# A change to a kernel

A Trainium2 kernel in raw Bass. Each change is traced through the code before it is run; then its result is given, and at the end why.

## The inputs

From the reference program:

~~~python
D_MODEL = 1024
BATCH = 1
SEQ = 256
DEPTH = 1
GRID_W = 64
CTX_LEN = 256
NORM_EPS = 1e-6
ROPE_BASE = 10000.0
MASK_VALUE = -1e30
DA_HEADS = 4
DA_HEAD_DIM = 64
Q_BLOCK = 128
WA_HEADS = 8
WA_KV_HEADS = 2
WA_GROUP = WA_HEADS // WA_KV_HEADS
WA_HEAD_DIM = 64
WINDOW = 128
BAND_BLOCK = WINDOW
QA_COLS = DA_HEADS * 2 * DA_HEAD_DIM
KA_COLS = DA_HEADS * 2 * DA_HEAD_DIM
VA_COLS = DA_HEADS * 2 * DA_HEAD_DIM
QB_COLS = WA_HEADS * WA_HEAD_DIM
KB_COLS = WA_KV_HEADS * WA_HEAD_DIM
VB_COLS = WA_KV_HEADS * WA_HEAD_DIM
IN_COLS = QA_COLS + KA_COLS + VA_COLS + QB_COLS + KB_COLS + VB_COLS
SPLIT_POINTS = [QA_COLS, QA_COLS + KA_COLS, QA_COLS + KA_COLS + VA_COLS,
                QA_COLS + KA_COLS + VA_COLS + QB_COLS,
                QA_COLS + KA_COLS + VA_COLS + QB_COLS + KB_COLS]
DA_OUT = DA_HEADS * 2 * DA_HEAD_DIM
WA_OUT = WA_HEADS * WA_HEAD_DIM
MIX_WIDTH = DA_OUT + WA_OUT
N_EXPERTS = 32
TOP_K = 4
D_EXPERT = 1024
SWIGLU_LIMIT = 7.0
MOBA_HEADS = 8
def setup_inputs(seed=0):
    out = dict(first_inputs(seed))
    for name, value in second_inputs(seed + 1).items():
        if name != "x":
            out[name + "_2"] = value
    return out
def setup_inputs(seed=0):
    import zlib
    import numpy as np
    out = dict(_drawn_inputs(seed))
    spreads = {}
    factors = {'norm1_g': 2.961,
     'lam_k1': 8.0,
     'lam_q2': 8.0,
     'sink': 64.0,
     'b_router': 3.815,
     'b_gate_up': 8.0,
     'b_down': 22.104,
     'norm_mem_2': 3.091,
     'ffn_conv_b_2': 3.446,
     'subln_g': 3.0,
     'swa_sinks_2': 4.478}
    for name, (base, spread) in spreads.items():
        noise = np.random.default_rng([zlib.crc32(name.encode()), seed]).standard_normal(out[name].shape)
        drawn = base * np.exp(spread * noise) if base else spread * noise
        out[name] = __import__('jax').numpy.asarray(drawn.astype(out[name].dtype))
    for name, factor in factors.items():
        out[name] = (out[name] * factor).astype(out[name].dtype)
    return out
~~~

## The kernel

This version passes the check below. Parts that the changes do not touch are left out, as marked.

~~~python
from contextlib import ExitStack
import numpy as np
import concourse.bass as bass
from concourse import mybir
F32 = mybir.dt.float32
F32R = mybir.dt.float32r
I32 = mybir.dt.int32
U32 = mybir.dt.uint32
ALU = mybir.AluOpType
ACT = mybir.ActivationFunctionType
AX = mybir.AxisListType
P = 128
D = 1024
KC = D // P
T = 256
TT = T // P
# ... lines 17 to 20 left out
MEM_SCALE = P ** -0.5
MASKED = -1e30
LAM_INIT = 0.2
N_EXPERTS = 32
TOP_K = 4
SLOTS = 64
ROUNDS_MORE = T // SLOTS - 1
D_EXPERT = 1024
FFN = 2816
FC = FFN // P
SWIGLU_LIMIT = 7.0
SWIGLU_ALPHA = 1.702
NUM_BUCKETS = 32
RING = 6
# ... lines 35 to 45 stand in the diff
         ("conv_w", 132), ("conv_b", 44), ("cvec", 16), ("w_router", 256), ("lam", 256), ("sink", 8),
         ("swa_sink", 8), ("b_router", 32)]
SMALL_AT = {}
SMALL_N = 0
for _name, _width in SMALL:
    SMALL_AT[_name] = (SMALL_N, _width)
    SMALL_N += _width
AT_X = 0
AT_HX = 2048
AT_YT = 6144
# ... lines 56 to 61 left out
AT_XG, AT_SGT, AT_S, AT_SG, AT_SEL = 6144, 7168, 7424, 7680, 7936
AT_KME, AT_VME, AT_BIAS, AT_BGU, AT_BDN = 4096, 5120, 10240, 13312, 15360
AT_G, AT_LIN, AT_SIGM, AT_U, AT_A, AT_AT, AT_Y = 16384, 16896, 17408, 17920, 18432, 18944, 19456
# ... lines 65 to 69 left out
AT_GMB, AT_GSW, AT_GME = 8192, 22272, 4096
# ... lines 71 to 100 left out
def build(nc, io, out):
    ctx = ExitStack()
    with ctx:
# ... lines 104 to 107 left out
        with nc.sbuf_tensor("ring", [P, RING, SLOT], F32) as ring:
            pass
        with nc.sbuf_tensor("ring_r", [P, RING, SLOT], F32R) as ring_r:
# ... lines 111 to 114 left out
        with nc.sbuf_tensor("arena", [P, ARENA], F32) as arena:
            pass
        with nc.sbuf_tensor("arena_r", [P, ARENA], F32R) as arena_r:
# ... lines 118 to 153 left out
        ps = ctx.enter_context(nc.psum_tensor("ps", [P, 8, 512], F32))
        bias_rows = nc.dram_tensor("bias_rows", [16, 512], F32)
        def col(name):
            at, width = SMALL_AT[name]
# ... lines 158 to 168 left out
        def slot(index, a):
            return ring[:, index, :].rearrange("p (a n) -> p a n", a=a)
        ident = col("ident")
# ... lines 172 to 190 left out
        xg, sgt, s_hot = buf(AT_XG, KC, 2 * SLOTS), buf(AT_SGT, T), buf(AT_S, TT, 2, SLOTS)
        sg_hot, esel = buf(AT_SG, TT, 2 * SLOTS), buf(AT_SEL, SLOTS)
        memT, bias = buf(AT_MEM, KC, T), buf(AT_BIAS, 8, 384)
        b_gu, b_dn = buf(AT_BGU, 2 * D_EXPERT), buf(AT_BDN, D)
        g_e, lin_e, sig_e, u_e, a_e = (buf(x, 512) for x in (AT_G, AT_LIN, AT_SIGM, AT_U, AT_A))
        aT_e, y_e = buf(AT_AT, 4, P), buf(AT_Y, 512)
# ... lines 197 to 205 left out
        gate = [buf(AT_GMB, KC, T), buf(AT_GSW, KC, T), buf(AT_GME, KC, T)]
# ... lines 207 to 216 left out
        slot_full = [sem(f"slot_full{i}") for i in range(RING)]
        ada_mm, moe_units, more_units = sem("ada_mm"), sem("moe_units"), sem("more_units")
# ... lines 219 to 256 left out
        class MoeSems:
            def __init__(self, pre):
                self.gather_mm, self.x_ready = sem(pre + "gather_mm"), sem(pre + "x_ready")
                self.s_ready, self.sel_ready = sem(pre + "s_ready"), sem(pre + "sel_ready")
                self.sg_ready, self.h_free = sem(pre + "sg_ready"), sem(pre + "h_free")
                self.g_ready, self.sig_ready = sem(pre + "g_ready"), sem(pre + "sig_ready")
                self.u_ready, self.a_ready = sem(pre + "u_ready"), sem(pre + "a_ready")
                self.at_mm, self.at_ready = sem(pre + "at_mm"), sem(pre + "at_ready")
                self.sgt_mm, self.sgt_ready = sem(pre + "sgt_mm"), sem(pre + "sgt_ready")
                self.y_ready, self.round_done = sem(pre + "y_ready"), sem(pre + "round_done")
# ... lines 267 to 274 stand in the diff
                out_.append(io[stream][at:at + P * n_].rearrange("(p n) -> p n", p=P))
                at += P * n_
            return out_
        w_gu, w_dn = io["w_gate_up"], io["w_down"]
        first, second = units("first", FIRST), units("second", SECOND)
        def unit_dst(index, src):
            return ring[:, index, 0:src.shape[1]]
        def filled(u):
# ... lines 283 to 293 stand in the diff
        COPIED = [i for i, (n, _) in enumerate(JOBS) if n[0] in "kv"]
        EARLY = 10
        MEM_JOB = 4
        BIAS_JOB = 2
        COL_BANKS = (6, 4, 3, 2)
        ROW_BANKS = (5, 7)
        PARTS1 = [(U_IN + u, 512, m) for u in range(4) for m in range(4)] + [(U_IN + 4, 2 * P, m) for m in range(2)]
        N_PARTS1 = len(PARTS1)
        JOB_PARTS = ([(0, 1), (2, 3)] + [(4 + i,) for i in range(4)] + [(8 + i // 2 * 2, 9 + i // 2 * 2) for i in range(4)]
                     + [(12, 13), (14, 15), (16,), (17,), ()])
# ... lines 304 to 354 left out
        def part_of(n, of):
            c, width, i = PARTS[n]
            v = of[:, SLOT_C[c % RING2], :]
            if width is None:
# ... lines 359 to 376 left out
        freed = [(ada_mm, n + 1) for n in range(4)]
        freed += [(proj_mm, 1 + max(LAST_JOB[p] for p in range(N_PARTS1) if PARTS1[p][0] == U_IN + u)) for u in range(5)]
        freed += [(kv_mm, 1), (kv_mm, 3)]
        freed += [(ada_mm, n + 1) for n in range(4, 12)] + [(out_mm, 2), (out_mm, 4), (kv_mm, 4)]
        freed_c = [(br_mm, 4 * (c - V_BR) + 4) if V_BR <= c < V_OUT
                   else (part_mm, 1 + max(n for n, part in enumerate(PARTS) if part[0] == c))
                   for c in range(len(second))]
        @block.sync
        def _(sp):
            def load(u, dst, src):
# ... lines 387 to 395 stand in the diff
                if u == U_IN + 4:
                    sp.dma_start(memT, io["memT"]).then_inc(mem_in, 16)
# ... lines 398 to 426 stand in the diff
            for k in range(KC):
                sp.wait_ge(o_set, k + 1)
                sp.dma_start(out[:, k, :], xT[:, k, :]).then_inc(o_out, 16)
            sp.wait_ge(o_out, 16 * KC)
        def bias_loads(engine, group, landed):
            for qt in range(TT):
                keys, at = P * (qt + 1), P * qt
                for quad in range(4):
                    q_last = P * qt + 32 * quad + 31
                    src = bass.AP(bias_rows, 512 * 8 * group + T - 1 - q_last, [[1, 32], [512, 8], [1, keys]])
                    engine.dma_start(bias[32 * quad:32 * quad + 32, :, at:at + keys], src).then_inc(landed, 16)
        BIAS_LOADS = 4 * TT
        @block.gpsimd
        def _(pool):
# ... lines 441 to 444 left out
            nc.gpsimd.memset(b_gu, 0.0).then_inc(bgu_zero, 1)
# ... lines 446 to 448 left out
        def _(pe):
            def mm(out_, lhsT, rhs, start, stop, **kw):
                return nc.tensor.matmul(out_, lhsT, rhs, start=start, stop=stop, **kw)
            def sum_squares(norm, src, bank, width, k0=0, k1=KC):
                for k in range(k0, k1):
                    pe.wait_ge(sq_set, KC * norm + k + 1)
                    mm(ps[:, bank, 0:width], ones[:], src[:, k % 2, :], k == 0, k == KC - 1).then_inc(sq_used, 1)
            pe.wait_ge(ones_set, 2)
            sum_squares(NORM1, sq, 7, 2 * T)
            def ada_rows(n, bank):
                u = n if n < 4 else U_MOD2 + n - 4
                w = slot(u % RING1, KC)
                pe.wait_ge(slot_full[u % RING1], filled(u))
# ... lines 462 to 468 left out
            def ada_turn(n, bank):
# ... lines 470 to 472 left out
                nc.tensor.transpose(ps[:, bank, 0:P], modrow[:, n % 2, :], ident).then_inc(ada_t, 1)
# ... lines 474 to 481 left out
            def project(n):
# ... lines 483 to 506 left out
                else:
                    wide = T if name[0] == "q" else 2 * T
# ... lines 509 to 584 left out
            def memory_job(n):
# ... lines 586 to 593 left out
                pe.wait_ge(slot_full[u % RING1], filled(u))
# ... lines 595 to 627 left out
            for n in range(4):
                u = U_OUT + n // 2
                w = slot(u % RING1, KC)
                pe.wait_ge(slot_full[u % RING1], filled(u))
# ... lines 632 to 658 left out
            for t in range(TT):
                mm(ps[:, 4, 32 * t:32 * t + 32], col("tri"), chosen[:, t, :], True, t == 0)
                if t:
                    mm(ps[:, 4, 32 * t:32 * t + 32], ones[:], chosen[:, 0, :], False, True)
            for t in range(TT):
                last = mm(ps[:, 4, 64:96], ones[:], chosen[:, t, :], t == 0, t == TT - 1)
            last.then_inc(rank_mm, 1)
            for t in range(TT):
                last = nc.tensor.transpose(ps[0:32, 5, P * t:P * t + P], gates[:, t, 0:N_EXPERTS], ident)
# ... lines 668 to 672 left out
            def start_sums(chunks):
                for m in chunks:
                    mm(ps[:, 4 + m // 2, T * (m % 2):T * (m % 2) + T], b_dn[0:N_EXPERTS, P * m:P * m + P], gates_t[:],
# ... lines 676 to 681 left out
            def round_pe(S, r, first):
                def gather(half):
                    for c in range(4):
                        for t in range(TT):
                            last = mm(ps[:, 2, P * c:P * c + P], hx2tm[:, t, P * (4 * half + c):P * (4 * half + c) + P],
                                      s_hot[:, t].rearrange("p a b -> p (a b)"), t == 0, t == TT - 1)
                    last.then_inc(S.gather_mm, 1)
                def combine():
                    for c in range(4):
                        for half in range(2):
                            m = 4 * half + c
                            rows_ = slice(SLOTS * half, SLOTS * half + SLOTS)
# ... lines 694 to 763 stand in the diff
            round_pe(MAIN, 0, start_sums)
            with if_more(pe):
                pe.sem_inc(more_units, 1)
                with pe.Fori(0, ROUNDS_MORE) as r:
                    round_pe(MORE, r, None)
            def columns(n, o, hi, lo):
                w_hi, w_lo = part_hi(n), part_of(n, ring_r)
                pe.wait_ge(w_lo_set, N_PARTS1 + n + 1)
                for k in range(KC):
                    if n == 0:
# ... lines 774 to 832 left out
            def turn_c(a):
# ... lines 834 to 838 left out
                for c in range(heads):
                    for kt in range(nk):
                        at = P * (nk * c + kt)
# ... lines 842 to 859 left out
            def branch(n):
# ... lines 861 to 865 left out
                pe.wait_ge(slot_full[SLOT_C[(V_BR + b) % RING2]], filled_c(V_BR + b))
# ... lines 867 to 908 left out
            def down(f, m):
                n = 2 * J_DN + f
                return split_product(ps[:, 4 + m // 2, T * (m % 2):T * (m % 2) + T], part_hi(n)[:, m, :],
                                     part_of(n, ring_r)[:, m, :], f_hi[:, f, :], f_lo[:, f, :], f == 0 and m % 2 == 0,
                                     f == FC - 1)
# ... lines 914 to 931 left out
        def _(act):
            A = nc.scalar.activation
            tables = [0]
            def load_table(func):
                at = tables[0]
# ... lines 937 to 968 left out
            def split_hi1(p):
                u = PARTS1[p][0]
                act.wait_ge(slot_full[u % RING1], filled(u))
                if p >= HI_PARTS:
                    act.wait_ge(proj_mm, LAST_JOB[p - HI_PARTS] + 1)
                A(part_hi(p), part1(p, ring), ACT.Copy).then_inc(w_hi_set, 1)
            split_hi1(0)
            for k in range(KC):
                act.wait_ge(hx_x, k + 1)
                A(hx_hi[:, k, 0:T], hx[:, k, 0:T], ACT.Copy).then_inc(h_hi_set, 1)
            for p in range(1, HI_PARTS):
                split_hi1(p)
            for k in range(KC):
                act.wait_ge(hx_c, k + 1)
                A(hx_hi[:, k, T:2 * T], hx[:, k, T:2 * T], ACT.Copy).then_inc(h_hi_set, 1)
# ... lines 984 to 1007 left out
            for n in range(EARLY):
                copy_job(n)
                if n == BIAS_JOB:
                    for g in range(2):
                        act.wait_ge(brow_mm, g + 1)
                        A(brow[0:8, g], ps[0:8, ROW_BANKS[g], :], ACT.Copy).then_inc(brow_set, 1)
# ... lines 1014 to 1025 left out
            def copy_turn(kind, s, c=0):
                act.wait_ge(pt_mm, turn(kind, s, c) + 1)
                src = ps[:, 2, :].rearrange("p (a b) -> p a b", a=4)
                if kind == "y":
                    A(yT[:, 0:4, P * s:P * s + P], src, ACT.Copy, scale=subln_s[:, 0:1]).then_inc(pt_set, 1)
                else:
                    if s >= 2:
                        act.wait_ge(pv_mm, s - 1)
                    A(pT_a[s % 2][:, c], src, ACT.Copy).then_inc(pt_set, 1)
            def copy_memory(n):
                act.wait_ge(kv_mm, n + 1)
                kind, i, _, bank = KV_JOBS[n]
                if kind == "k":
                    A(k_me[:, 2 * i:2 * i + 2], ps[:, bank, :].rearrange("p (a b) -> p a b", a=2),
                      ACT.Copy).then_inc(kv_act, 1)
                else:
                    A(v_me[:, i], ps[:, bank, :], ACT.Copy).then_inc(kv_act, 1)
            for a in range(N_AT + 2):
# ... lines 1044 to 1068 left out
                if a - 2 in (3, 7):
# ... lines 1070 to 1072 left out
                    A(y_da, ps[:, 3, :], ACT.Copy).then_inc(ov_set, 1)
# ... lines 1074 to 1077 left out
                if a - 2 >= N_DA:
                    qt, j = step_a(a - 2)
                    act.wait_ge(pv_mm, a - 1)
                    A(yT[:, 4 + j, P * qt:P * qt + P], ps[:, 3, 0:P], ACT.Copy).then_inc(pv_set, 1)
# ... lines 1082 to 1085 left out
            act.dma_start(b_dn[0:N_EXPERTS], io["b_down"][0]).then_inc(bdn_in, 16)
# ... lines 1087 to 1098 left out
            act.dma_start(b_gu[0:N_EXPERTS], io["b_gate_up"][0]).then_inc(bgu_in, 16)
            for n in range(4):
                act.wait_ge(tm_mm, n + 1)
                A(hx2tm[:, n // 2, 512 * (n % 2):512 * (n % 2) + 512], ps[:, n % 2, :], ACT.Copy).then_inc(tm_set, 1)
                if n == 1:
                    act.wait_ge(top_set, 1)
                    for t in range(TT):
                        A(top_e[:, t], top_v[:, t, 0:TOP_K], ACT.Exp, bias=top_n[:, t:t + 1],
                          accum_out=top_s[:, t:t + 1]).then_inc(tope_set, 1)
            act.wait_ge(gt_mm, 1)
            A(gates_t[:], ps[0:N_EXPERTS, 5, 0:T], ACT.Copy).then_inc(gt_set, 1)
            load_table(ACT.Sigmoid)
            def round_act(S, r):
                A(y_e, small[:, SMALL_AT["cos"][0]:SMALL_AT["cos"][0] + 512], ACT.Copy, scale=0.0).then_inc(S.y_ready, 1)
                A(sgt, cos, ACT.Copy, scale=0.0).then_inc(S.sgt_ready, 1)
                def copy_gather(half, n):
# ... lines 1115 to 1136 stand in the diff
                act.wait_ge(MAIN.round_done, 1)
                with act.Fori(0, ROUNDS_MORE) as r:
                    round_act(MORE, r)
                    act.wait_ge(MORE.round_done, r + 1)
            load_table(ACT.Sqrt)
            def split_hi_part(n):
                act.wait_ge(slot_full[SLOT_C[PARTS[n][0] % RING2]], filled_c(PARTS[n][0]))
                if n >= HI_PARTS:
                    act.wait_ge(part_mm, n - HI_PARTS + 1)
                A(part_hi(n), part_of(n, ring), ACT.Copy).then_inc(w_hi_set, 1)
# ... lines 1147 to 1149 left out
            def copy_c(n):
# ... lines 1151 to 1153 left out
                pair = src.rearrange("p (a b) -> p a b", a=2)
                if name == "gate":
                    A(gate[i // 4][:, 2 * (i % 4):2 * (i % 4) + 2], pair, ACT.Tanh, scale=0.5).then_inc(c_act, 1)
                    return
                if name == "kvsw":
                    for kv in range(2):
                        for half in range(2):
                            A(k_sw[HD * half:HD * half + HD, kv], ps[HD * kv:HD * kv + HD, n % 2, 0:T], ACT.Copy)
                    dst, src = v_sw, ps[:, n % 2, T:2 * T].rearrange("p (a b) -> p a b", a=2)
                elif name == "vmb":
                    dst, src = v_mb[:, :, T * i:T * i + T], pair
                else:
                    to = {"qmb": q_mb, "kmb": k_mb, "qsw": q_sw, "qme": q_me}[name]
                    dst, src = to[:, 2 * i:2 * i + 2], pair
                A(dst, src, ACT.Copy).then_inc(c_act, 1)
            for n in range(HI_PARTS):
                split_hi_part(n)
            for k in range(KC):
# ... lines 1172 to 1175 left out
                A(sq_mix[:, k % 2, T:2 * T], xT[:, k], ACT.Square, scale=col("final_g")[:, k:k + 1]).then_inc(sq_set, 1)
# ... lines 1177 to 1181 left out
            for k in range(KC):
                act.wait_ge(h_set, k + 1)
                A(x_hi[:, k], h[:, k], ACT.Copy).then_inc(h_hi_set, 1)
# ... lines 1185 to 1188 left out
            def copy_turn_c(s):
# ... lines 1190 to 1194 left out
                A(pT_c[s % 2][:, 0:heads, 0:nk, :], ps[:, 2, 0:P * heads * nk].rearrange("p (a b c) -> p a b c", a=heads, b=nk),
                  ACT.Copy).then_inc(c_pts, 1)
            for a in range(N_C + 2):
                if c_filler(a) is None and 1 <= a <= N_C:
                    copy_turn_c(a - 1)
                if a < N_C:
# ... lines 1201 to 1205 left out
                    for c in range(heads):
                        src = s_c[:, b, c, 0:keys] if kind < 2 else ps[:, 4 + 2 * b, 0:keys]
                        A(e_c[:, b, c, 0:keys], src, ACT.Exp, bias=negm[:, b, c:c + 1],
                          scale=MEM_SCALE if kind == 2 else 1.0, accum_out=esum[:, b, c:c + 1]).then_inc(c_exp, 1)
# ... lines 1210 to 1218 left out
                if a >= 2:
                    kind, j, qt, keys, heads = step_c(a - 2)
                    act.wait_ge(c_pv, a - 1)
                    A(oT[kind][:, j, P * qt:P * qt + P], ps[:, 3, 0:P], ACT.Copy).then_inc(c_pvs, 1)
            load_table(ACT.Sqrt)
            split_hi(J_OUT + 1)
            for i in range(4):
                act.wait_ge(mg_set, 4 + i + 1)
                A(x_hi[:, 2 * i:2 * i + 2], merged[:, 2 * i:2 * i + 2], ACT.Copy).then_inc(mg_hi_set, 1)
            for n in range(4):
# ... lines 1229 to 1231 left out
                A(mix[:, 2 * n:2 * n + 2], ps[:, n % 2, :].rearrange("p (a b) -> p a b", a=2),
                  ACT.Copy, scale=0.5).then_inc(mix_set, 1)
# ... lines 1234 to 1242 left out
            for k in range(KC):
                act.wait_ge(h_set, KC + k + 1)
                A(x_hi[:, k], h[:, k], ACT.Copy).then_inc(h_hi_set, 1)
            def hidden_hi(n):
                act.wait_ge(f_set, n + 1)
                A(f_hi[:, 2 * n:2 * n + 2], fT[:, 2 * n:2 * n + 2], ACT.Copy).then_inc(f_hi_set, 1)
            for n in range(FC // 2):
                if n >= 2:
                    act.wait_ge(f_set, n - 1)
                for two in range(2):
                    act.wait_ge(part_mm, done(J_UP + 2 * n + two))
                    for c in range(2):
                        ch = FC * two + 2 * n + c
                        A((u_gate, u_val)[two][n % 2][:, c], ps[:, 2 * (n % 2) + two, T * c:T * c + T], ACT.Identity,
                          bias=col("conv_b")[:, ch:ch + 1],
                          scale=col("conv_w")[:, 88 + ch:89 + ch]).then_inc(tap2_set, 1)
# ... lines 1259 to 1275 left out
        def _(dve):
# ... lines 1277 to 1281 left out
            V.tensor_reduce(lamv[:, 0:2], lamw[:], AX.X, ALU.add).then_inc(lam_set, 1)
# ... lines 1283 to 1317 left out
            def normed_lo(k, half):
                at = slice(T * half, T * half + T)
# ... lines 1320 to 1322 left out
            def modulated(k, half):
                at = slice(T * half, T * half + T)
# ... lines 1325 to 1341 left out
            def rope(n):
                if n in ROPED:
# ... lines 1344 to 1347 left out
                    def wide(x):
                        return x.rearrange("p (a b) -> p a b", a=nt)
# ... lines 1350 to 1374 left out
            def maxima(a):
# ... lines 1376 to 1384 left out
                if a < N_DA:
                    V.tensor_scalar(negm[:, b], mx[:, b], -QK_SCALE, None, ALU.mult).then_inc(max_set, 1)
                else:
                    link(V.scalar_tensor_tensor(mx[:, b], mx[:, b], QK_SCALE, col("sink")[:, 2 * j:2 * j + 2], ALU.mult,
                                                ALU.max))
                    V.tensor_scalar(negm[:, b], mx[:, b], -1.0, None, ALU.mult).then_inc(max_set, 1)
            def normalise(s):
                b = s % 2
                dve.wait_ge(exp_set, 2 * (s + 1))
                if s < N_DA:
# ... lines 1395 to 1397 left out
                    V.scalar_tensor_tensor(e_a[:, b, 0], e_a[:, b, 0], rsum[:, b, 0:1], e_a[:, b, 1], ALU.mult,
                                           ALU.add).then_inc(p_set, 1)
                else:
# ... lines 1401 to 1403 left out
                    for c in range(2):
                        V.tensor_scalar(e_a[:, b, c], e_a[:, b, c], rsum[:, b, c:c + 1], None,
                                        ALU.mult).then_inc(p_set, 1)
            for a in range(N_AT + 1):
# ... lines 1408 to 1420 left out
                if a in (5, 9):
                    dve.wait_ge(osq_set, a // 4)
                    link(V.tensor_reduce(oss[:], heads(o_sq), AX.X, ALU.add))
                    V.tensor_scalar(oss[:], oss[:], 1.0 / P, EPS, ALU.mult, ALU.add).then_inc(oms_set, 1)
                if a in (6, 10):
                    dve.wait_ge(oroot_set, a // 5)
                    link(V.reciprocal(oss[:], oss[:]))
                    V.tensor_tensor(heads(y_da), heads(y_da), oss[:].unsqueeze(2).to_broadcast([P, 4, P]),
                                    ALU.mult).then_inc(yda_set, 1)
# ... lines 1430 to 1432 left out
            for m in range(KC):
                dve.wait_ge(out_mm, m // 2 + 1)
                V.scalar_tensor_tensor(xT[:, m], ps[:, m // 2 % 2, T * (m % 2):T * (m % 2) + T], modcol[:, 16 + m, 0:1],
                                       xT[:, m], ALU.mult, ALU.add).then_inc(x1_set, 1)
# ... lines 1437 to 1440 left out
            V.tensor_tensor(logits[:], ps[:, 3, 0:64].rearrange("p (a b) -> p a b", a=TT),
                            col("b_router").unsqueeze(1).to_broadcast([P, TT, N_EXPERTS]), ALU.add).then_inc(log_set, 1)
# ... lines 1443 to 1446 left out
            V.tensor_scalar(top_n[:], top_v[:, :, 0], -1.0, None, ALU.mult).then_inc(top_set, 1)
# ... lines 1448 to 1467 left out
            for t in range(TT):
                last = V.tensor_reduce(gates[:, t, 0:N_EXPERTS], pick[:, t].rearrange("p k e -> p e k"), AX.X, ALU.add)
# ... lines 1470 to 1472 left out
            link(V.scalar_tensor_tensor(rank[:, :, 0:N_EXPERTS], ps[:, 4, 0:64].rearrange("p (a b) -> p a b", a=TT), 1.0,
                                        chosen[:], ALU.add, ALU.mult))
            link(V.tensor_scalar(rank[:, :, 0:N_EXPERTS], rank[:, :, 0:N_EXPERTS], -1.0, None, ALU.add))
            V.tensor_copy(most_i[:], most[:]).then_inc(most_set, 1)
            reverse32 = [31 - i for i in range(32)]
            def round_dve(S, r, first):
                def one_hots(e0):
                    for t in range(TT):
                        for jj in range(2):
                            last = V.tensor_scalar(s_hot[:, t, jj], col("iota_slot")[:, 0:SLOTS],
                                                   rank[:, t, bass.ds(e0 + jj, 1)], None, ALU.is_equal)
                    last.then_inc(S.s_ready, 1)
                def selector(e):
                    V.tensor_copy(esel, ident[:, bass.ds(e, 1)].to_broadcast([P, SLOTS])).then_inc(S.sel_ready, 1)
                def gated(e, also=None):
                    for t in range(TT):
                        last = V.tensor_scalar(sg_hot[:, t], col("iota_slot"), rank[:, t, bass.ds(e, 1)],
                                               gates[:, t, bass.ds(e, 1)], ALU.is_equal, ALU.mult)
                        if t == 0 and also is not None:
                            last.then_inc(also, 1)
                    last.then_inc(S.sg_ready, 1)
                if S is MORE:
                    V.tensor_scalar(rank[:], rank[:], -float(SLOTS), None, ALU.add).then_inc(S.shifted, 1)
                    dve.wait_ge(S.shifted, r + 1)
                one_hots(0)
                selector(0)
# ... lines 1499 to 1527 stand in the diff
                flat = arena[:, AT_BIAS:AT_BIAS + 8 * 384]
                link(V.stream_shuffle(flat, flat, reverse32))
            round_dve(MAIN, 0, before_experts)
            dve.wait_ge(most_set, 1)
            with dve.If(dve.value_load(most_i[0:1, 0:1], min_val=0, max_val=T) > SLOTS):
                with dve.Fori(0, ROUNDS_MORE) as r:
                    round_dve(MORE, r, None)
            for m in range(KC):
                V.scalar_tensor_tensor(xT[:, m], ps[:, 4 + m // 2, T * (m % 2):T * (m % 2) + T], modcol[:, 40 + m, 0:1],
                                       xT[:, m], ALU.mult, ALU.add).then_inc(x2_pre, 1)
            def split_lo_part(n):
                dve.wait_ge(w_hi_set, N_PARTS1 + n + 1)
                V.tensor_tensor(part_of(n, ring_r), part_of(n, ring), part_hi(n).bitcast(F32),
# ... lines 1541 to 1547 left out
            V.tensor_scalar(fin[:, 0], ps[:, 2, 0:T], 1.0 / D, EPS, ALU.mult, ALU.add).then_inc(fin_ms, 1)
            link(V.tensor_scalar(fin[:, 1], ps[:, 2, 0:T], EPS / D, EPS * EPS, ALU.mult, ALU.add))
            V.scalar_tensor_tensor(nrm[:, 0], ps[:, 2, T:2 * T], 1.0 / D, fin[:, 1], ALU.mult, ALU.add).then_inc(ms_set, 1)
# ... lines 1551 to 1568 left out
            def maxima_c(a):
# ... lines 1570 to 1585 left out
                V.tensor_scalar(negm[:, b, 0:heads], mx[:, b, 0:heads], -MEM_SCALE if kind == 2 else -1.0, None,
                                ALU.mult).then_inc(c_max, 1)
# ... lines 1588 to 1600 left out
            part = [buf(AT_E2 + 512 * b, 2, T) for b in range(2)]
            def merge(n):
# ... lines 1603 to 1607 left out
                V.scalar_tensor_tensor(dst, gate[b][:, chunks], 1.0, src, ALU.add, ALU.mult).then_inc(br_used, 1)
                if b:
# ... lines 1610 to 1612 left out
                    V.tensor_tensor(merged[:, chunks], (gate[0] if b == 1 else merged)[:, chunks], part[n % 2],
                                    ALU.add).then_inc(mg_set, 1)
# ... lines 1615 to 1637 left out
            for k in range(KC + 1):
                if k < KC:
                    times(mix[:, k], mix[:, k], col("mix_post")[:, k:k + 1]).then_inc(y_set, 1)
                if k >= 1:
                    dve.wait_ge(y_set, k)
                    V.tensor_tensor(xT[:, k - 1], xT[:, k - 1], mix[:, k - 1], ALU.add).then_inc(x3_set, 1)
# ... lines 1644 to 1646 left out
            def product(n):
                dve.wait_ge(gelu_set, n + 1)
                dve.wait_ge(conv_set, 2 * n + 2)
                V.tensor_tensor(fT[:, 2 * n:2 * n + 2], gelu, u_val[n % 2], ALU.mult).then_inc(f_set, 1)
# ... lines 1651 to 1654 left out
            for n in range(FC // 2):
                for two in range(2):
                    u = (u_gate, u_val)[two][n % 2]
                    for tap, late in ((1, 1), (0, 2)):
                        for c in range(2):
                            ch = FC * two + 2 * n + c
                            src = ps[:, 2 * (n % 2) + two, T * c:T * c + T]
                            if tap:
                                dve.wait_ge(tap2_set, 4 * n + 2 * two + 2)
# ... lines 1664 to 1713 left out
    half = NUM_BUCKETS // 2
# ... lines 1715 to 1720 left out
def laid_out(plan, weights):
    flat = []
    for name, at, width, n in plan:
        w = weights[name].reshape(-1, P, weights[name].shape[-1])
        part = w[at:at + n // D] if width is None else w[:, :, at:at + width]
        flat.append(part.transpose(1, 0, 2).reshape(-1))
    return np.concatenate(flat)
def kernel(**inputs):
# ... lines 1729 to 1733 left out
    for name, src in (("b_mod", "b_mod"), ("norm1_g", "norm1_g"), ("norm2_g", "norm2_g"), ("final_g", "final_g"),
                      ("mix_pre", "norm_mix_pre_2"), ("mix_post", "norm_mix_post_2"), ("ffn_pre", "norm_ffn_pre_2"),
                      ("ffn_post", "norm_ffn_post_2"), ("mem_g", "norm_mem_2"), ("subln", "subln_g"),
                      ("conv_w", "ffn_conv_w_2"), ("conv_b", "ffn_conv_b_2")):
# ... lines 1738 to 1741 left out
    for name, src in (("sink", "sink"), ("swa_sink", "swa_sinks_2"), ("b_router", "b_router")):
# ... lines 1743 to 1759 left out
    for n, a in arrays.items():
        a = np.ascontiguousarray(a)
        feeds["in_" + n] = a
        io[n] = nc.dram_tensor("in_" + n, a.shape, mybir.dt.from_np(a.dtype), kind="ExternalInput").ap()
# ... lines 1764 to 1767 left out
~~~

## The check

Each version is built for the chip and then run in the instruction-level simulator with its race detector on. The run must end, and the outputs must be finite and agree with the reference within bounds. A version can fail by a data race, a semaphore race, a deadlock, NaN or inf, wrong values, a read of memory that it has not written, or a refusal by the build. The simulator fills memory that was never written with NaN and refuses most reads of bytes that still belong to an earlier tile.

## Change 1, to the kernel above

~~~diff
--- before.py
+++ after.py
@@ -35,11 +35,11 @@
 SLOT = 4096
 RING1 = RING - 2
 RING2 = RING - 1
-SLOT_MOE = (4, 5, 2, 3, 0, 1)
+PAIRS = (4, 2, 0)
 SLOT_C = (4, 2, 3, 0, 1)
 PART = 1024
 HI_PARTS = SLOT // PART
-UNITS_EXPERT = 6
+UNITS_EXPERT = 3
 SMALL = [("ident", 128), ("tri", 128), ("cos", T), ("sin", T), ("wmask", 2 * P), ("iota_slot", 128),
          ("iota_expert", 32), ("b_mod", 48), ("norm1_g", 8), ("norm2_g", 8), ("final_g", 8),
          ("mix_pre", 8), ("mix_post", 8), ("ffn_pre", 8), ("ffn_post", 8), ("mem_g", 8), ("subln", 1),
@@ -267,8 +267,8 @@
                 self.shifted = sem(pre + "shifted")
         MAIN, MORE = MoeSems("m_"), MoeSems("f_")
         more_full = [sem(f"more_full{i}") for i in range(RING)]
-        MAIN.units, MAIN.units0, MAIN.full, MAIN.full0 = moe_units, 0, slot_full, lambda q: filled_moe(q)
-        MORE.units, MORE.units0, MORE.full, MORE.full0 = more_units, 1, more_full, lambda q: 16
+        MAIN.units, MAIN.units0, MAIN.full, MAIN.filled = moe_units, 0, slot_full, lambda q: fills1(PAIRS[q])
+        MORE.units, MORE.units0, MORE.full, MORE.filled = more_units, 1, more_full, lambda q: 0
         def units(stream, plan):
             at, out_ = 0, []
             for _, _, _, n_ in plan:
@@ -283,11 +283,9 @@
             return 16 * (u // RING1 + 1)
         def fills1(at):
             return len(range(at, U_MOE, RING1)) if at < RING1 else 0
-        def filled_moe(q):
-            return 16 * (fills1(SLOT_MOE[q]) + 1)
         def filled_c(c):
             at = SLOT_C[c % RING2]
-            return 16 * (fills1(at) + (N_EXPERTS if at in SLOT_MOE[::2] else 0) + c // RING2 + 1)
+            return 16 * (fills1(at) + (N_EXPERTS if at in PAIRS else 0) + c // RING2 + 1)
         JOBS = ([("qa", 0), ("qa", 1)] + [("ka", i) for i in range(4)] + [("va", i) for i in range(4)]
                 + [("qb", 0), ("qb", 1), ("kb", 0), ("vb", 0), ("vt", 0)])
         ROPED = [i for i, (n, _) in enumerate(JOBS) if n[0] in "qk"]
@@ -387,9 +385,20 @@
                 if u >= RING1:
                     sp.wait_ge(*freed[u - RING1])
                 sp.dma_start(dst, src).then_inc(slot_full[u % RING1], 16)
-            def expert_pair(e, q):
-                at = SLOT_MOE[q]
-                return ring[:, at:at + 2, :].rearrange("p a n -> p (a n)"), w_gu[e, q // 2] if q < 4 else w_dn[e]
+            def pair_of(q, src, full):
+                at = PAIRS[q]
+                sp.dma_start(ring[:, at:at + 2, :].rearrange("p a n -> p (a n)"), src).then_inc(full[at], 16)
+            def stream(units, base, full):
+                def step(e, third):
+                    sp.wait_ge(units, e * UNITS_EXPERT + (base - 2))
+                    pair_of(0, w_gu[e, 1], full)
+                    sp.wait_ge(units, e * UNITS_EXPERT + (base - 1))
+                    pair_of(1, w_dn[e - 1], full)
+                    sp.wait_ge(units, e * UNITS_EXPERT + base)
+                    pair_of(2, third, full)
+                with sp.Fori(1, N_EXPERTS - 1) as e:
+                    step(e, w_gu[e + 1, 0])
+                step(N_EXPERTS - 1, w_dn[N_EXPERTS - 1])
             sp.dma_start(xT, io["xT"]).then_inc(x_in, 16)
             sp.dma_start(hx[:, :, T:2 * T], io["ctxT"]).then_inc(ctx_in, 16)
             for u, src in enumerate(first):
@@ -398,29 +407,26 @@
                 load(u, unit_dst(u % RING1, src), src)
                 if u == U_MOD2 + 1:
                     sp.wait_ge(proj_mm, JOBS.index(("vb", 0)) + 1)
-                    sp.dma_start(*expert_pair(0, 0)).then_inc(slot_full[SLOT_MOE[0]], 16)
-            for q in range(2, UNITS_EXPERT, 2):
-                for at in (SLOT_MOE[q], SLOT_MOE[q + 1]):
+                    pair_of(0, w_gu[0, 0], slot_full)
+            for q, src in ((1, w_gu[0, 1]), (2, w_gu[1, 0])):
+                for at in (PAIRS[q], PAIRS[q] + 1):
                     sp.wait_ge(*freed[max(range(at, U_MOE, RING1))])
-                sp.dma_start(*expert_pair(0, q)).then_inc(slot_full[SLOT_MOE[q]], 16)
-            with sp.Fori(1, N_EXPERTS) as e:
-                for q in range(0, UNITS_EXPERT, 2):
-                    sp.wait_ge(moe_units, e * UNITS_EXPERT + (q + 2 - RING))
-                    sp.dma_start(*expert_pair(e, q)).then_inc(slot_full[SLOT_MOE[q]], 16)
+                pair_of(q, src, slot_full)
+            stream(moe_units, 0, slot_full)
             sp.wait_ge(most_set, 1)
             count = sp.value_load(most_i[0:1, 0:1], min_val=0, max_val=T)
             with sp.If(count > SLOTS):
                 sp.wait_ge(moe_units, UNITS_EXPERT * N_EXPERTS)
                 with sp.Fori(0, ROUNDS_MORE) as r:
-                    with sp.Fori(0, N_EXPERTS) as e:
-                        sp.wait_ge(more_units, r * (UNITS_EXPERT * N_EXPERTS) + e * UNITS_EXPERT + 1)
-                        for q in range(0, UNITS_EXPERT, 2):
-                            sp.dma_start(*expert_pair(e, q)).then_inc(more_full[SLOT_MOE[q]], 16)
+                    sp.wait_ge(more_units, r * (UNITS_EXPERT * N_EXPERTS) + 1)
+                    for q, src in ((0, w_gu[0, 0]), (1, w_gu[0, 1]), (2, w_gu[1, 0])):
+                        pair_of(q, src, more_full)
+                    stream(more_units, r * (UNITS_EXPERT * N_EXPERTS) + 1, more_full)
                 sp.wait_ge(more_units, ROUNDS_MORE * UNITS_EXPERT * N_EXPERTS + 1)
             for c, src in enumerate(second):
                 at = SLOT_C[c % RING2]
                 if c < RING2:
-                    sp.wait_ge(moe_units, UNITS_EXPERT * (N_EXPERTS - 1) + SLOT_MOE.index(at) + 1)
+                    sp.wait_ge(moe_units, UNITS_EXPERT * (N_EXPERTS - 1) + 1 + PAIRS.index(at // 2 * 2))
                 else:
                     sp.wait_ge(*freed_c[c - RING2])
                 sp.dma_start(unit_dst(at, src), src).then_inc(slot_full[at], 16)
@@ -694,70 +700,96 @@
                             last = mm(ps[:, 4 + m // 2, T * (m % 2):T * (m % 2) + T], y_e[rows_, P * c:P * c + P],
                                       sgt[rows_, :], False, False, skip_group_check=True)
                     return last
+                def gathered(p, second_half):
+                    pe.wait_ge(S.x_ready, r * 32 + (p * 2 + 1 + int(second_half)))
+                def biases(e):
+                    pe.wait_ge(S.h_free, r * 33 + (e + 1))
+                    pe.wait_ge(S.sel_ready, r * 33 + (e + 1))
+                    for n in range(2):
+                        for half in range(2):
+                            at = 1024 * half + 512 * n
+                            mm(ps[SLOTS * half:SLOTS * half + SLOTS, n, :], esel, b_gu[:, at:at + 512], True, False)
+                def wide(q, a):
+                    return ring[:, PAIRS[q]:PAIRS[q] + 2, :].rearrange("p a n -> p (a n)").rearrange("p (a n) -> p a n", a=a)
+                def filled_pair(q, fills):
+                    pe.wait_ge(S.full[PAIRS[q]], (r * N_EXPERTS + fills) * 16 + 16 * S.filled(q))
+                def gate_up(j, q, fills, second_half):
+                    w = wide(q, 4)
+                    filled_pair(q, fills)
+                    for kk in range(4):
+                        k = 4 * second_half + kk
+                        for n in range(2):
+                            for half in range(2):
+                                at = 1024 * half + 512 * n
+                                last = mm(ps[SLOTS * half:SLOTS * half + SLOTS, n, :], xg[:, k, SLOTS * j:SLOTS * j + SLOTS],
+                                          w[:, kk, at:at + 512], False, k == KC - 1)
+                    last.then_inc(S.units, 1)
+                def down(q, part):
+                    w = wide(q, KC)
+                    for f in range(4 * part, 4 * part + 4):
+                        for half in range(2):
+                            last = mm(ps[SLOTS * half:SLOTS * half + SLOTS, 3, :],
+                                      aT_e[:, f % 4, SLOTS * (f // 4):SLOTS * (f // 4) + SLOTS],
+                                      w[:, f, 512 * half:512 * half + 512], f == 0, f == KC - 1)
+                    if part:
+                        last.then_inc(S.units, 1)
+                def turn_gates(e):
+                    pe.wait_ge(S.sg_ready, r * 32 + (e + 1))
+                    for t in range(TT):
+                        last = nc.tensor.transpose(ps[:, 3, P * t:P * t + P], sg_hot[:, t, :], ident)
+                    last.then_inc(S.sgt_mm, 1)
+                def turn_hidden(e):
+                    pe.wait_ge(S.a_ready, r * 32 + (e + 1))
+                    for b in range(4):
+                        last = nc.tensor.transpose(ps[:, 2, P * b:P * b + P], a_e[:, P * b:P * b + P], ident)
+                    last.then_inc(S.at_mm, 1)
+                def combined(e):
+                    pe.wait_ge(S.y_ready, r * 33 + (e + 2))
+                    pe.wait_ge(S.sgt_ready, r * 33 + (e + 2))
+                    return combine()
+                def body(e, j, pair):
+                    biases(e)
+                    gate_up(j, 2, e, 0)
+                    combined(e - 2)
+                    turn_gates(e - 1)
+                    turn_hidden(e - 1)
+                    gate_up(j, 0, e + 1, 1)
+                    pe.wait_ge(S.at_ready, r * 32 + e)
+                    if pair is not None:
+                        pe.wait_ge(S.s_ready, r * 17 + (pair + 1))
+                        gather(0)
+                    pe.wait_ge(S.sgt_ready, r * 33 + (e + 1))
+                    filled_pair(1, e + 1)
+                    down(1, 0)
+                    if pair is not None:
+                        gathered(pair, False)
+                        gather(1)
+                    down(1, 1)
+                    if pair is not None:
+                        gathered(pair, True)
                 pe.wait_ge(S.s_ready, r * 17 + 1)
                 gather(0)
                 if first is not None:
                     first(range(4))
-                pe.wait_ge(S.x_ready, r * 34 + 1)
+                gathered(0, False)
                 gather(1)
-                with pe.Fori(0, N_EXPERTS // 2) as i:
-                    for j in range(2):
-                        e = i * 2 + j
-                        pe.wait_ge(S.h_free, r * 33 + (e + 1))
-                        pe.wait_ge(S.sel_ready, r * 33 + (e + 1))
-                        if j == 0:
-                            pe.wait_ge(S.x_ready, r * 34 + (i * 2 + 2))
-                        for n in range(2):
-                            for half in range(2):
-                                at = 1024 * half + 512 * n
-                                mm(ps[SLOTS * half:SLOTS * half + SLOTS, n, :], esel, b_gu[:, at:at + 512], True, False)
-                        for q in range(4):
-                            w = slot(SLOT_MOE[q], 2)
-                            if q % 2 == 0:
-                                pe.wait_ge(S.full[SLOT_MOE[q]], (r * N_EXPERTS + e) * 16 + S.full0(q))
-                            for kk in range(2):
-                                k = 2 * q + kk
-                                for n in range(2):
-                                    for half in range(2):
-                                        at = 1024 * half + 512 * n
-                                        last = mm(ps[SLOTS * half:SLOTS * half + SLOTS, n, :],
-                                                  xg[:, k, SLOTS * j:SLOTS * j + SLOTS], w[:, kk, at:at + 512],
-                                                  False, k == KC - 1)
-                            last.then_inc(S.units, 1)
-                        pe.wait_ge(S.y_ready, r * 33 + (e + 1))
-                        pe.wait_ge(S.sgt_ready, r * 33 + (e + 1))
-                        combine()
-                        pe.wait_ge(S.sg_ready, r * 33 + (e + 1))
-                        for t in range(TT):
-                            last = nc.tensor.transpose(ps[:, 3, P * t:P * t + P], sg_hot[:, t, :], ident)
-                        last.then_inc(S.sgt_mm, 1)
-                        if j == 1:
-                            pe.wait_ge(S.s_ready, r * 17 + (i + 2))
-                            pe.wait_ge(S.at_ready, r * 32 + e)
-                            gather(0)
-                            pe.wait_ge(S.x_ready, r * 34 + (i * 2 + 3))
-                            gather(1)
-                            pe.wait_ge(S.x_ready, r * 34 + (i * 2 + 4))
-                        pe.wait_ge(S.a_ready, r * 32 + (e + 1))
-                        for b in range(4):
-                            last = nc.tensor.transpose(ps[:, 2, P * b:P * b + P], a_e[:, P * b:P * b + P], ident)
-                        last.then_inc(S.at_mm, 1)
-                        pe.wait_ge(S.at_ready, r * 32 + (e + 1))
-                        pe.wait_ge(S.sgt_ready, r * 33 + (e + 2))
-                        for q in range(4, UNITS_EXPERT):
-                            w = slot(SLOT_MOE[q], 4)
-                            if q % 2 == 0:
-                                pe.wait_ge(S.full[SLOT_MOE[q]], (r * N_EXPERTS + e) * 16 + S.full0(q))
-                            for kk in range(4):
-                                f = 4 * (q - 4) + kk
-                                for half in range(2):
-                                    last = mm(ps[SLOTS * half:SLOTS * half + SLOTS, 3, :],
-                                              aT_e[:, f % 4, SLOTS * (f // 4):SLOTS * (f // 4) + SLOTS],
-                                              w[:, kk, 512 * half:512 * half + 512], f == 0, f == KC - 1)
-                            last.then_inc(S.units, 1)
-                pe.wait_ge(S.y_ready, r * 33 + 33)
-                pe.wait_ge(S.sgt_ready, r * 33 + 33)
-                combine().then_inc(S.round_done, 1)
+                gathered(0, True)
+                biases(0)
+                gate_up(0, 0, 1, 0)
+                gate_up(0, 1, 1, 1)
+                with pe.Fori(0, N_EXPERTS // 2 - 1) as i:
+                    body(i * 2 + 1, 1, i + 1)
+                    body(i * 2 + 2, 0, None)
+                body(N_EXPERTS - 1, 1, None)
+                turn_hidden(N_EXPERTS - 1)
+                combined(N_EXPERTS - 2)
+                turn_gates(N_EXPERTS - 1)
+                pe.wait_ge(S.at_ready, r * 32 + N_EXPERTS)
+                pe.wait_ge(S.sgt_ready, r * 33 + (N_EXPERTS + 1))
+                filled_pair(2, N_EXPERTS)
+                down(2, 0)
+                down(2, 1)
+                combined(N_EXPERTS - 1).then_inc(S.round_done, 1)
             def if_more(engine):
                 engine.wait_ge(most_set, 1)
                 return engine.If(engine.value_load(most_i[0:1, 0:1], min_val=0, max_val=T) > SLOTS)
@@ -1115,22 +1147,36 @@
                     act.wait_ge(S.gather_mm, n)
                     A(xg[:, 4 * half:4 * half + 4, :], ps[:, 2, :].rearrange("p (a b) -> p a b", a=4),
                       ACT.Copy).then_inc(S.x_ready, 1)
+                def gate(e):
+                    act.wait_ge(S.g_ready, r * 32 + (e + 1))
+                    A(sig_e, g_e, ACT.Sigmoid, scale=SWIGLU_ALPHA).then_inc(S.sig_ready, 1)
+                def copy_gates(e):
+                    act.wait_ge(S.sgt_mm, r * 32 + (e + 1))
+                    A(sgt, ps[:, 3, 0:T], ACT.Copy).then_inc(S.sgt_ready, 1)
+                def copy_hidden(e):
+                    act.wait_ge(S.at_mm, r * 32 + (e + 1))
+                    A(aT_e, ps[:, 2, :].rearrange("p (a b) -> p a b", a=4), ACT.Copy).then_inc(S.at_ready, 1)
+                def copy_down(e, unit):
+                    act.wait_ge(S.units, (r * N_EXPERTS + e) * UNITS_EXPERT + (unit + S.units0))
+                    A(y_e, ps[:, 3, :], ACT.Copy).then_inc(S.y_ready, 1)
+                def body(e, pair):
+                    copy_gates(e - 1)
+                    copy_hidden(e - 1)
+                    gate(e)
+                    if pair is not None:
+                        for half in range(2):
+                            copy_gather(half, r * 32 + (pair * 2 + (half + 1)))
+                    copy_down(e - 1, 5)
                 for half in range(2):
-                    copy_gather(half, r * 34 + (half + 1))
-                with act.Fori(0, N_EXPERTS // 2) as i:
-                    for j in range(2):
-                        e = i * 2 + j
-                        act.wait_ge(S.g_ready, r * 32 + (e + 1))
-                        A(sig_e, g_e, ACT.Sigmoid, scale=SWIGLU_ALPHA).then_inc(S.sig_ready, 1)
-                        act.wait_ge(S.sgt_mm, r * 32 + (e + 1))
-                        A(sgt, ps[:, 3, 0:T], ACT.Copy).then_inc(S.sgt_ready, 1)
-                        if j == 1:
-                            for half in range(2):
-                                copy_gather(half, r * 34 + (i * 2 + (half + 3)))
-                        act.wait_ge(S.at_mm, r * 32 + (e + 1))
-                        A(aT_e, ps[:, 2, :].rearrange("p (a b) -> p a b", a=4), ACT.Copy).then_inc(S.at_ready, 1)
-                        act.wait_ge(S.units, (r * N_EXPERTS + e) * UNITS_EXPERT + (UNITS_EXPERT + S.units0))
-                        A(y_e, ps[:, 3, :], ACT.Copy).then_inc(S.y_ready, 1)
+                    copy_gather(half, r * 32 + (half + 1))
+                gate(0)
+                with act.Fori(0, N_EXPERTS // 2 - 1) as i:
+                    body(i * 2 + 1, i + 1)
+                    body(i * 2 + 2, None)
+                body(N_EXPERTS - 1, None)
+                copy_hidden(N_EXPERTS - 1)
+                copy_gates(N_EXPERTS - 1)
+                copy_down(N_EXPERTS - 1, 3)
             round_act(MAIN, 0)
             act.wait_ge(most_set, 1)
             with act.If(act.value_load(most_i[0:1, 0:1], min_val=0, max_val=T) > SLOTS):
@@ -1499,29 +1545,33 @@
                 gated(0, S.h_free)
                 if first is not None:
                     first()
-                with dve.Fori(0, N_EXPERTS // 2) as i:
-                    for j in range(2):
-                        e = i * 2 + j
-                        if j == 0:
-                            dve.wait_ge(S.gather_mm, r * 34 + (i * 2 + 2))
-                            one_hots(i * 2 + 2)
-                        dve.wait_ge(S.units, (r * N_EXPERTS + e) * UNITS_EXPERT + (4 + S.units0))
-                        hidden = ps[:, 0:2, :].rearrange("p n (f two) -> p n f two", two=2)
-                        two_banks = lambda x: x.rearrange("p (n f) -> p n f", n=2)
-                        V.tensor_scalar(two_banks(g_e), hidden[:, :, :, 0], SWIGLU_LIMIT, None,
-                                        ALU.min).then_inc(S.g_ready, 1)
-                        V.tensor_scalar(two_banks(lin_e), hidden[:, :, :, 1], -SWIGLU_LIMIT, SWIGLU_LIMIT, ALU.max,
-                                        ALU.min).then_inc(S.h_free, 1)
-                        selector(e + 1)
-                        dve.wait_ge(S.h_free, r * 33 + (e + 2))
-                        V.scalar_tensor_tensor(u_e, lin_e, 1.0, g_e, ALU.add, ALU.mult).then_inc(S.u_ready, 1)
-                        dve.wait_ge(S.sig_ready, r * 32 + (e + 1))
-                        dve.wait_ge(S.u_ready, r * 32 + (e + 1))
-                        V.tensor_tensor(a_e, u_e, sig_e, ALU.mult).then_inc(S.a_ready, 1)
-                        dve.wait_ge(S.sgt_mm, r * 32 + (e + 1))
-                        gated(e + 1)
-                dve.wait_ge(S.gather_mm, r * 34 + 34)
-                dve.wait_ge(S.sg_ready, r * 33 + 33)
+                def expert(e, unit):
+                    dve.wait_ge(S.units, (r * N_EXPERTS + e) * UNITS_EXPERT + (unit + S.units0))
+                    hidden = ps[:, 0:2, :].rearrange("p n (f two) -> p n f two", two=2)
+                    two_banks = lambda x: x.rearrange("p (n f) -> p n f", n=2)
+                    V.tensor_scalar(two_banks(g_e), hidden[:, :, :, 0], SWIGLU_LIMIT, None, ALU.min).then_inc(S.g_ready, 1)
+                    V.tensor_scalar(two_banks(lin_e), hidden[:, :, :, 1], -SWIGLU_LIMIT, SWIGLU_LIMIT, ALU.max,
+                                    ALU.min).then_inc(S.h_free, 1)
+                    selector(e + 1)
+                    dve.wait_ge(S.h_free, r * 33 + (e + 2))
+                    V.scalar_tensor_tensor(u_e, lin_e, 1.0, g_e, ALU.add, ALU.mult).then_inc(S.u_ready, 1)
+                    dve.wait_ge(S.sig_ready, r * 32 + (e + 1))
+                    dve.wait_ge(S.u_ready, r * 32 + (e + 1))
+                    V.tensor_tensor(a_e, u_e, sig_e, ALU.mult).then_inc(S.a_ready, 1)
+                def next_pair(p):
+                    dve.wait_ge(S.gather_mm, r * 32 + p * 2)
+                    one_hots(p * 2)
+                next_pair(1)
+                expert(0, 2)
+                with dve.Fori(0, N_EXPERTS // 2 - 1) as i:
+                    expert(i * 2 + 1, 1)
+                    gated(i * 2 + 1)
+                    next_pair(i + 2)
+                    expert(i * 2 + 2, 1)
+                    gated(i * 2 + 2)
+                expert(N_EXPERTS - 1, 1)
+                gated(N_EXPERTS - 1)
+                dve.wait_ge(S.sg_ready, r * 32 + 32)
                 dve.wait_ge(S.round_done, r + 1)
             def before_experts():
                 dve.wait_ge(bias_in, 16 * BIAS_LOADS)
~~~

### Trace

1. Hunks in diff order.
   - Constants: `PAIRS = (4, 2, 0)` replaces `SLOT_MOE`, and `UNITS_EXPERT` goes from 6 to 3.
   - `MAIN.filled`/`MORE.filled` count earlier fills, and `filled_c` tests `at in PAIRS`.
   - SP: `pair_of` and `stream` load ring slot pairs (4,5), (2,3), (0,1). The gates on the second stream change too.
   - PE: `round_pe` is skewed. `body(e)` runs gate/up of e with down of e-1 and combine of e-2, on banks 0-1, 2, 3 and 4-7.
   - ACT: the order of copies in `round_act`, with `x_ready`/`gather_mm` at 32 per round.
   - DVE: `expert`, `gated`, `next_pair`. `sg_ready` is 32 per round, and the waits on `sgt_mm` and on the last gather go.

2. Unit numbering on PE. The prologue's two `gate_up` calls give units 1 and 2. `body(e)` gives 3e (pair 2), 3e+1 (pair 0) and 3e+2 (`down(1, 1)`). Body 1 gives 3, 4, 5; body 16 gives 48, 49, 50; body 31 gives 93, 94, 95; the tail's `down(2, 1)` gives 96 = 3*32. Consumers: `expert(0, 2)` waits 2, `expert(e, 1)` waits 3e+1, `copy_down(e - 1, 5)` waits 3e+2, `copy_down(31, 3)` waits 96. `units0 = 1` for MORE matches `pe.sem_inc(more_units, 1)`. All agree.

3. Does SP overwrite a pair still being read, or load the wrong weights? First loads: pair 0 = `w_gu[0, 0]`, pair 1 = `w_gu[0, 1]`, pair 2 = `w_gu[1, 0]`.
   - Step 1 waits 1 and loads `w_gu[1, 1]` into pair 0, waits 2 and loads `w_dn[0]` into pair 1, waits 3 and loads `w_gu[2, 0]` into pair 2.
   - Step 16 waits 46, 47, 48; these are body 15's pair 0 and down, then body 16's pair 2.
   - Step 31 waits 91, 92, 93 and puts `w_dn[31]` in pair 2.
   
   Each wait names the last reader. The Fori ends at e=30, so `w_gu[e + 1, 0]` reaches 31 and stays in bounds.

4. Fill counts. Each pair gets 32 fills in MAIN. PE waits fill 1 of pairs 0 and 1, then in `body(e)` fill e of pair 2 and e+1 of pairs 0 and 1, and fill 32 of pair 2 in the tail. Body 1 reads pair 2's `w_gu[1, 0]`, pair 0's `w_gu[1, 1]` and pair 1's `w_dn[0]`, which is right. `16 * S.filled(q)` adds the first-phase fills of slots 4, 2, 0 and is zero for `more_full`. Could two fills in flight meet one wait, the hazard the Trainium skill's DMA page describes? A later fill is issued only after a unit that follows PE's wait for the earlier one, so no. `filled_c` adds 32 for slots 4, 2 and 0, which agrees.

5. Second stream reuse: `UNITS_EXPERT * (N_EXPERTS - 1) + 1 + PAIRS.index(at // 2 * 2)` gives 94 for slot 4, 95 for slots 2 and 3, 96 for 0 and 1. Body 31's pair 0 is unit 94, its down 95, the tail 96. These fit.

6. MORE loads: round r waits 96r+1, so all units of the earlier round are in. `base = 96r + 1` makes step 1 wait 96r+2, the round's first unit. The final wait 289 = 3*96+1 is reached.

7. Views: `wide(q, 4)` is 4 x 2048 over the pair's 8192 floats, covering k = 4*second_half+kk. `wide(q, KC)` is 8 x 1024 for f 0 to 7. Operand shapes per matmul are as before.

8. Gathers and xg. Pairs 0 to 15, two halves each: 32 increments of `gather_mm` and `x_ready`. Body 2i+1 uses xg of pair i (j=1), then gathers pair i+1; body 2i+2 uses it with j=0. Expert 30 sits on pair 15, gathered in body 29, and body 31 uses j=1 without a gather. May `copy_gather` overwrite xg under `gate_up`? It waits on a gather issued after both `gate_up` calls, and the Trainium skill says matmuls start and complete in program order. `s_ready` totals 1+1+15 = 17, and `next_pair(p)` waits 2p gathers, so s_hot is free. `next_pair(16)` indexes rank columns 32 and 33, the same columns the removed loop's last trip took.

9. Bank 2: `turn_hidden(e-1)`, then wait `at_ready >= e`, `gather(0)`, `gathered(pair, False)`, `gather(1)`, `gathered(pair, True)`. Every PE write follows ACT's last read. In even bodies the at_ready wait alone covers the next transpose.

10. Bank 3: `combined(e - 2)` waits `y_ready >= e`: the initial one plus copies of experts 0 to e-2, so `copy_down(e-2)` has left the bank before `turn_gates(e - 1)`. `down` follows `sgt_ready >= e+1`, the copy of gates e-1. The split down with a gather between its parts is in another bank, so its flags survive.

11. Banks 0 and 1: `biases(e)` waits `h_free >= e+1`; the seed gives 1 and `expert(e-1)` gives e+1. The group stays open over combine (banks 4-7), bank 3 and bank 2, none of which clears its bits.

12. Combine pairing: at `body(e)` y_e and sgt both hold e-2, because `copy_gates(e-1)` waits `sgt_mm >= e`, issued after that combine, and `copy_down(e-1)` waits 3e+2. Body 1 combines the zeros written at the start of `round_act`. The tail waits 32 for expert 30 and 33 for 31; both counters end at 33.

13. The dropped `sgt_mm` wait: can `gated(e)` overwrite sg_hot before `turn_gates(e - 1)` has read it? `gated(e)` follows `expert(e, 1)`, which waits unit 3e+1, and that `gate_up` is issued after `turn_gates(e - 1)` in the same body. Ordered. `sg_ready` totals 1+31 = 32. esel: `selector(e+1)` follows units after `biases(e)`. a_e, u_e and sig_e are rewritten only after unit 3(e+1)+1, behind `turn_hidden(e)` and its `a_ready` wait. g_e is held by `sig_ready`. aT_e is rewritten after `at_mm`, behind the earlier down.

14. Could the skew deadlock? Body 1: PE needs `at_ready` 1 and `sgt_ready` 2; ACT runs `copy_gates(0)` and `copy_hidden(0)` first. ACT's `gate(1)` needs unit 4, already issued without any wait on later ACT work. Then `copy_gather` releases PE, and DVE's `next_pair(2)` waits gather 4 afterwards. `gated(1)` precedes that wait; body 2's `turn_gates(1)` needs `gated(1)`. SP's loads for body 1 need only units 1, 2 and 3. In the tail ACT's copy_hidden then copy_gates match PE's order.

15. Round boundary in MORE: `next_pair(16)` has waited 32r+32 gathers, and DVE then waits `sg_ready` and `round_done` before rank is shifted. Counters per round (32, 33, 17) match the factors of r. Lines left out, such as the b_gu landing wait, keep their place.

16. Weighing: no count or lifetime failed. The riskiest new access is the write of sg_hot without an `sgt_mm` wait, closed by `dve.wait_ge(S.units, ...)` in `expert`. The remaining risk is a builder rule on the new index expressions. The forecast is a pass.

Verdict before the run: it passes the check (chance of passing: 88 in 100).

### Result

The version passed the check. It also gave the right result on a Trainium2 chip.

## Why change 1 passed

A near version deadlocked:

~~~text
DeadlockException: Deadlock detected!
simulate(): machine quiescent with 43 timeline(s) still parked — deadlock:
  core 0 I-2112: parked on SemWait { wait: SyncWait { sync_type: semaphore, id: 212, ant_name: Some("m_x_ready"), wait_mode: sem_ge_reg, wait_value: None, wait_reg: Some("PE_tmp_2109") }, receive_overhead_ns: 29 }
  core 0 I-323: parked on SemWait { wait: SyncWait { sync_type: semaphore, id: 190, ant_name: Some("c_max"), wait_mode: sem_ge_imm, wait_value: Some(8), wait_reg: None }, receive_overhead_ns: 8 }
[cut]
~~~

From that version to this one:

~~~diff
--- before.py
+++ after.py
@@ -1565,10 +1565,10 @@
                 expert(0, 2)
                 with dve.Fori(0, N_EXPERTS // 2 - 1) as i:
-                    expert(i * 2 + 1, 4)
+                    expert(i * 2 + 1, 1)
                     gated(i * 2 + 1)
                     next_pair(i + 2)
-                    expert(i * 2 + 2, 4)
+                    expert(i * 2 + 2, 1)
                     gated(i * 2 + 2)
-                expert(N_EXPERTS - 1, 4)
+                expert(N_EXPERTS - 1, 1)
                 gated(N_EXPERTS - 1)
                 dve.wait_ge(S.sg_ready, r * 32 + 32)
~~~

The easiest place to break is the unit number that `expert` waits for on DVE. In `body(1)`, PE issues unit 3 (pair 2) and unit 4 (pair 0), and then stops at `gathered(pair, False)`, before `down(1, 1)` issues unit 5. `copy_gather`, which raises `x_ready`, stands behind `gate(e)` in ACT's body. `gate(1)` needs `g_ready` 2, which comes from DVE's `expert(1)`. DVE must therefore be released by a unit that is issued before that stop. `expert(i * 2 + 1, 1)` waits for 3 + 1 = 4, the last gate/up unit of expert 1.

The near version passed 4, so DVE waited for 3 + 4 = 7. That is body 2's pair 0 unit, which lies behind the gather. DVE waits for PE's unit 7, PE for ACT's `x_ready`, and ACT for DVE's `g_ready`. The message prints a wait on `m_x_ready` with a PE register. Its value is not printed; by the code it is likely 3, the first half of pair 1. The `c_max` wait is likely only a later phase that was never reached. With 4, expert 31 would also ask for 97, while MAIN issues only 96 units.

The deciding rule comes from the code: a wait must not name an increment that stands behind a result the waiter gives only after that wait.

The trace in hindsight. Step 14 decided it, with step 2's count: `gate(1)` needs unit 4, which PE issues before it waits for ACT's gather copy. That is the order the near version broke.

One detail of step 14 is false: "SP's loads for body 1 need only units 1, 2 and 3". Body 1 reads `w_gu[1, 0]`, loaded before the stream, `w_gu[1, 1]` after unit 1 and `w_dn[0]` after unit 2. Unit 3 gates `w_gu[2, 0]`, which body 2 reads. The conclusion stands.

Step 16 ranked the `sg_hot` write as riskiest; the line it names, the `S.units` wait in `expert`, is also the one the near version got wrong. The pass settles its doubt about index expressions. Step 15's remark on the b_gu landing wait rested on lines left out.

To carry over. When a loop is skewed across engines and its units are renumbered, recompute each wait's unit and check that the producer issues it before it blocks on anything that the waiter's result after that wait must release.
